# A change to a kernel

A Trainium2 kernel in raw Bass. Each change is traced through the code before it is run; then its result is given, and at the end why.

## The inputs

From the reference program:

~~~python
D_MODEL = 2048
BATCH = 1
SEQ = 512
DEPTH = 1
PLE_DIM = 256
D_CONV = D_MODEL // 2
CONV_K = 3
D_REC = D_MODEL // 2
HG_HEAD_DIM = 128
HG_HEADS = D_REC // HG_HEAD_DIM
HG_VDIM = D_REC // HG_HEADS
CHUNK = 64
EPS = 1e-6
LB_FLOOR = 1e-30
IN_SPLITS = [D_CONV, D_CONV, D_CONV, D_CONV,
             D_REC, D_REC, D_REC, D_REC,
             D_MODEL, D_MODEL]
IN_COLS = sum(IN_SPLITS)
ATTN_WIDTH = D_MODEL // 2
HEAD_DIM_ATTN = 128
N_HEADS_ATTN = ATTN_WIDTH // HEAD_DIM_ATTN
DILATION_PATTERNS = ((128, 1), (512, 4), (2048, 16))
RET_WIDTH = D_MODEL // 2
N_HEADS_RET = 4
RET_V_DIM = RET_WIDTH // N_HEADS_RET
RET_QK_DIM = RET_V_DIM // 2
RET_CHUNK = 128
MIX_WIDTH = ATTN_WIDTH + RET_WIDTH
IN_SPLIT_SIZES = (ATTN_WIDTH, ATTN_WIDTH, ATTN_WIDTH, ATTN_WIDTH,
                  N_HEADS_RET * RET_QK_DIM, N_HEADS_RET * RET_QK_DIM, RET_WIDTH, RET_WIDTH)
IN_PROJ_WIDTH = sum(IN_SPLIT_SIZES)
NORM_EPS = 1e-6
MASK_VALUE = -1e30
_drawn_inputs = setup_inputs
def setup_inputs(seed=0):
    out = dict(first_inputs(seed))
    for name, value in second_inputs(seed + 1).items():
        if name != "x":
            out[name + "_2"] = value
    return out
def setup_inputs(seed=0):
    import zlib
    import numpy as np
    out = dict(_drawn_inputs(seed))
    spreads = {}
    factors = {'norm_mix_g': 3.964,
     'hg_norm_g': 8.0,
     'ple_norm_g': 8.0,
     'final_norm_g': 2.703,
     'norm_gain_2': 8.0,
     'b_ada_2': 3.572,
     'final_gain_2': 2.844}
    for name, (base, spread) in spreads.items():
        noise = np.random.default_rng([zlib.crc32(name.encode()), seed]).standard_normal(out[name].shape)
        drawn = base * np.exp(spread * noise) if base else spread * noise
        out[name] = __import__('jax').numpy.asarray(drawn.astype(out[name].dtype))
    for name, factor in factors.items():
        out[name] = (out[name] * factor).astype(out[name].dtype)
    return out
~~~

## The kernel

This version passes the check below. Parts that the changes do not touch are left out, as marked.

~~~python
from collections import deque
import numpy as np
import concourse.bass as bass
from concourse import mybir
F32 = mybir.dt.float32
F32R = mybir.dt.float32r
F16 = mybir.dt.float16
U16 = mybir.dt.uint16
ALU = mybir.AluOpType
ACT = mybir.ActivationFunctionType
S = 512
D = 2048
# ... lines 13 to 15 left out
TOEP = 896
# ... lines 17 to 29 left out
class Signal:
    def __init__(self, nc, name, by=1):
        self.sem, self.by, self.n, self.at = nc.alloc_semaphore(name), by, 0, {}
    def step(self, *events):
        self.n += self.by
        for e in events:
            assert e not in self.at, e
            self.at[e] = self.n
        return self.by
class Engine:
    def __init__(self, e):
        self.e, self.met, self.table = e, {}, None
    def wait_ge(self, signal, value):
        if self.met.get(signal, 0) < value:
            self.e.wait_ge(signal.sem, value)
            self.met[signal] = value
# ... lines 46 to 79 left out
def idle(n):
    for _ in range(n):
        yield
class Turns:
    def __init__(self):
        self.chores, self.specials, self.pace, self.owed = deque(), deque(), 1.0, 0.0
# ... lines 86 to 96 left out
    def rest(self, n):
        if self.specials:
            self.specials.appendleft(idle(n))
    def finish(self, queue):
        while queue:
            yield from self.piece(queue)
class Feed:
    def __init__(self, part):
        self.part, self.n = part, 0
# ... lines 106 to 110 left out
def _plan():
# ... lines 112 to 115 left out
    for half in range(2):
        for name, c in (("fl", fl), ("q", q), ("iv", iv), ("cg", cg), ("xa", xa), ("bg", bg), ("za", za)):
            add((name, half), "w_in", 0, 16, c + 512 * half)
    for half in range(2):
# ... lines 120 to 132 left out
    qa, ka, va, zat, qr, kr, vr, zr = 0, 1024, 2048, 3072, 4096, 4608, 5120, 6144
# ... lines 134 to 150 left out
HALF = [slice(0, 256), slice(256, 512)]
# ... lines 152 to 162 left out
def build(nc, xT, pT, vec, logits, cst, masks, ident, w_in, w_a, w_b, w_o, w_gate, w_proj,
# ... lines 164 to 166 left out
    T, A, V, G, Y = (Engine(e) for e in (nc.tensor, nc.scalar, nc.vector, nc.gpsimd, nc.sync))
    base = 16512
    def sb(name, shape, dt, at):
        return nc.alloc_sbuf_tensor_at(name, [128] + shape, dt, offset=base + at)
# ... lines 171 to 177 left out
    ONES = ONES_R[:, :].bitcast(F32)
    ONE0 = sb("ONE0", [128], F32, 73728 + 10 * 2048)
    IDN = sb("IDN", [128], F32, C0 + 512)
    MASK = sb("MASK", [8, 128], U16, C0 + 1024)
    VV = sb("V", [NVEC], F32, C0 + 3072)
# ... lines 183 to 185 left out
    W0 = C0 + 3680 + 4 * NVEC
# ... lines 187 to 193 left out
    bank = [nc.alloc_psum_tensor(f"bank{i}", [128, 512], F32) for i in range(8)]
    dense = Signal(nc, "dense_matmuls")
    side = Signal(nc, "side_matmuls")
    hi = Signal(nc, "weights_hi")
    lo = Signal(nc, "weights_lo")
    xhi = Signal(nc, "operand_hi")
    xlo = Signal(nc, "operand_lo")
    ev_a = Signal(nc, "bank_read_by_act")
    ev_d = Signal(nc, "bank_read_by_dve")
    act = Signal(nc, "act_work")
    dve = Signal(nc, "dve_work")
    pool = Signal(nc, "pool_work")
    raw = [Signal(nc, f"raw{i}", 16) for i in range(NRAW)]
    ld = {name: Signal(nc, f"load_{name}", 16) for name in
          ("vec", "log", "idn", "msk", "x0", "x1", "x2", "x4", "x7", "x11", "w0", "xt0", "xt1", "xt2", "xt3", "p", "cst",
# ... lines 209 to 214 stand in the diff
    shared = [False]
    def take(n, low, high):
        got = [b for b in age if shared[0] or low <= b < high][:n]
        for b in got:
            age.remove(b)
            age.append(b)
        return got
    def special_bank(key, by, event):
        b = take(1, NDENSE, 8)[0]
        banks[key] = b
        was, held[b] = held[b], (by, event)
        return bank[b], was
    def free_by(name):
        return ev_a if name[0] in ("iv", "cg", "ga", "gb", "proj", "gate", "kr", "vr", "qa", "ka", "va") else ev_d
    pe_turns, act_turns, dve_turns, sp_turns = Turns(), Turns(), Turns(), Turns()
    def pe_dense(name, xh, xl, ready, swap=False, kmap=None, fed=False, cols=slice(0, 512)):
        nk = NK[name]
        mine = take(4, 0, NDENSE)
        banks[name] = mine
# ... lines 234 to 236 left out
        for k in range(nk):
# ... lines 238 to 245 left out
            for q, i, parts in work:
# ... lines 247 to 255 left out
                for j in parts:
# ... lines 257 to 267 left out
                    ins = nc.tensor.matmul(bank[b][:, cols], l, r[:, cols], start=first, stop=final)
                    done = [(name, i)] * (j == 2 and q == nk - 1)
                    done += [("unit", n)] * (j == 2 and k % 2 == 1 and (q, i) == work[-1][:2])
                    if done:
                        ins.then_inc(dense.sem, dense.step(*done))
# ... lines 273 to 276 left out
    def act_dense(name, feed=None, ahead=2):
        for k in range(NK[name]):
            n = FIRST[name] + k // 2
            while made["hi"] < hi_upto(n, k):
                m = made["hi"]
                made["hi"] += 1
                if m == 0:
                    yield from feed.upto(1)
                    A.wait_ge(ld["w0"], (yield ld["w0"], 0))
                    nc.scalar.copy(WH[:, 0, 0], RAW[:, 0, 0]).then_inc(hi.sem, hi.step("first"))
                    A.wait_ge(raw[0], (yield raw[0], 0))
                    nc.scalar.copy(WH[:, 0, 1], RAW[:, 0, 1]).then_inc(hi.sem, hi.step(0))
# ... lines 289 to 292 left out
                nc.scalar.copy(WH[:, m % NSPL], RAW[:, m % NRAW]).then_inc(hi.sem, hi.step(m))
# ... lines 294 to 298 left out
    def dve_dense(name, feed=None, ahead=2):
        for k in range(NK[name]):
            n = FIRST[name] + k // 2
            while made["lo"] < lo_upto(n, k):
# ... lines 303 to 314 left out
                nc.vector.tensor_tensor(WL[:, m % NSPL], RAW[:, m % NRAW], WH[:, m % NSPL].bitcast(F32),
                                        ALU.subtract).then_inc(lo.sem, lo.step(m))
# ... lines 317 to 334 left out
    def load_unit():
# ... lines 336 to 338 left out
        if m >= NRAW:
            Y.wait_ge(lo, (yield lo, m - NRAW))
            if 0 <= m - NRAW - FIRST["qr", 0] < 8:
                Y.wait_ge(dve, (yield dve, ("bq", 2 * (m - NRAW - FIRST["qr", 0]) + 1)))
        nc.sync.dma_start(RAW[:, m % NRAW], weights[w][row:row + 256, col:col + 512]
                          .rearrange("(k p) n -> p k n", p=128)
                          ).then_inc(raw[m % NRAW].sem, raw[m % NRAW].step(m))
    def sp_dense(name):
        for k in range(NK[name]):
# ... lines 348 to 353 stand in the diff
        if event:
            ins.then_inc(side.sem, side.step(event))
    def ones_sum2(out, high, low, event):
        nc.tensor.matmul(out[:, :], ONES_R[:, :], high, start=True, stop=False)
        nc.tensor.matmul(out[:, :], ONES_R[:, :], low, start=False, stop=True
                         ).then_inc(side.sem, side.step(event))
    def rsqrt_act(key, m, y):
# ... lines 361 to 364 left out
        nc.scalar.activation(y, y, ACT.Exp, scale=-0.5).then_inc(act.sem, act.step((key, "y")))
    def rsqrt_dve(key, scale, m, y, t):
        yield from mean_dve(key, scale, m)
        yield from root_dve(key, m, y, t)
    def mean_dve(key, scale, m, eps=EPS):
# ... lines 370 to 395 left out
    VN = sb("VN", [4, 512], F32, W0 + 24576)
# ... lines 397 to 404 left out
    AT = sb("AT", [512], F32, W0 + 86272)
    KT = sb("KT", [3, 128], F32, W0 + 88320)
    ST = sb("ST", [3, 128], F32, W0 + 89856)
    KEYS = sb("KEYS", [512], F32, W0 + 91392)
    TMP = sb("TMP", [2, 512], F32, W0 + 94464)
    ATD = AT[:, :].rearrange("p (c x) -> p c x", x=128)
    CH = [slice(128 * c, 128 * c + 128) for c in range(4)]
    def feed_raw_act():
        A.wait_ge(ld["vec"], (yield ld["vec"], 0))
# ... lines 414 to 426 left out
                nc.scalar.dma_start(IDN[:, :], ident).then_inc(ld["idn"].sem, ld["idn"].step(0))
# ... lines 428 to 484 left out
    def norm0_pe():
        b, was = special_bank("r0", dve, ("r0", "m"))
# ... lines 487 to 620 left out
    QUERIES = XX[:, 1]
# ... lines 622 to 625 left out
    def hgrn_pe(i, hh):
        half = hh // 4
        kk, q = KK[:, i], Q[:, i]
        def product_bank(levels):
            b, was = special_bank(("prod", hh, levels[0]), dve, ("take", hh, levels[-1]))
# ... lines 631 to 645 left out
        def within_tiles(lev, b, at):
            h = 1 << (lev - 1)
            T.wait_ge(dve, (yield dve, ("xl", hh, lev)))
            for n in range(16):
# ... lines 650 to 652 left out
                ins = nc.tensor.matmul(b[y:y + 32, c].rearrange("p (n x) -> p n x", x=h), t,
# ... lines 654 to 662 left out
        def across_halves(b):
            T.wait_ge(dve, (yield dve, ("xl", hh, 7)))
            x = level_rows(7)
            for n in range(8):
                c, p = n // 2, n % 2
                ins = tile_product(b, 64 * (c % 2) + 32 * p, 64 + 64 * (c // 2),
                                   x[:, 64 * n - 32 * p:64 * n - 32 * p + 32], x[:, 128 * c + 64:128 * c + 128])
            return ins
        def keys_by_token(b):
            T.wait_ge(dve, (yield dve, ("keys", hh)))
            T.wait_ge(ld["idn"], (yield ld["idn"], 0))
            for c in range(3):
                ins = nc.tensor.transpose(b[:, CH[c]], KEYS[:, CH[c]], IDN[:, :])
            ins.then_inc(side.sem, side.step(("kt", hh)))
        def chunk_sums(b):
# ... lines 678 to 680 left out
            for c in range(3):
                ins = nc.tensor.matmul(b[:, CH[c]], KT[:, c], VN[:, c, 128 * i:128 * i + 128], start=True, stop=True)
            ins.then_inc(side.sem, side.step(("sums", hh)))
# ... lines 684 to 689 left out
        ins = yield from within_tiles(3, b, 256)
# ... lines 691 to 698 left out
        ins = yield from across_halves(b)
# ... lines 700 to 702 left out
        b, was = special_bank(("kt", hh), act, ("kt", hh))
# ... lines 704 to 707 left out
        b, was = special_bank(("sums", hh), dve, ("state", hh, 2))
# ... lines 709 to 712 left out
        b, was = special_bank(("av", hh), dve, ("o", hh))
        T.wait_ge(was[0], (yield was))
        b2, was = special_bank(("hn", hh), dve, (("hn", hh), "m"))
# ... lines 716 to 719 left out
        for c in range(4):
            ins = nc.tensor.matmul(b[:, CH[c]], VN[:, c, 128 * i:128 * i + 128], AT[:, CH[c]],
# ... lines 722 to 725 left out
                ins.then_inc(side.sem, side.step(("av", hh)))
# ... lines 727 to 734 left out
        half = hh // 4
# ... lines 736 to 761 left out
                                 ).then_inc(act.sem, act.step(("low", hh, lev)))
# ... lines 763 to 769 left out
                             ).then_inc(act.sem, act.step(("low", hh, 8)))
# ... lines 771 to 791 left out
    def hgrn_dve(i, hh):
        half = hh // 4
        lf, kk, q, r = LF[:, i], KK[:, i], Q[:, i], RR[:, :]
        def take_diagonal():
# ... lines 796 to 802 left out
            for y in range(0, 128, 32):
# ... lines 804 to 806 left out
                ins = nc.vector.copy_predicated(ATD[rows, :, rows], msk, src)
            ins.then_inc(dve.sem, dve.step(("take", hh, 0)))
        def take_within(lev):
            h = 1 << (lev - 1)
            at = 256 if lev in (3, 5) else 0
# ... lines 812 to 817 left out
        def take_across(lev):
# ... lines 819 to 822 left out
            for odd in range(2):
                for p in range(2):
                    if lev == 6:
                        y, rows, cols, at = 64 * p + 32 * odd, slice(64 * p, 64 * p + 32), 64 * p + 32, 0
                    else:
                        y, rows, cols, at = 64 * odd + 32 * p, slice(32 * p, 32 * p + 32), 64, 64
                    src = b[y:y + 32, at:at + 2 * w].rearrange("p (c t) -> p c t", c=2)
                    dst = ATD[rows, odd::2, cols:cols + w]
                    ins = nc.vector.tensor_copy(dst, src)
# ... lines 832 to 1036 left out
    BQ = sb("BQ", [512], F32, W0 + 98688)
# ... lines 1038 to 1079 left out
    def feed_xg_dve():
        V.wait_ge(dve, (yield dve, "gf"))
        for k in range(16):
            V.wait_ge(xhi, (yield xhi, ("xg", k)))
            nc.vector.scalar_tensor_tensor(
                out=XL[:, k], in0=X1[:, k], scalar=GF[:, k:k + 1], in1=XH[:, k].bitcast(F32),
                op0=ALU.mult, op1=ALU.subtract).then_inc(xlo.sem, xlo.step(("xg", k)))
# ... lines 1087 to 1131 left out
    def spill_sp():
        for k in range(16):
            if k % 4 == 3:
                Y.wait_ge(dve, (yield dve, ("x3", k)))
# ... lines 1136 to 1138 left out
    YY = sb("Y", [16, 512], F32, W0 + 32768)
    V2 = sb("V2", [4, 1024], F32, W0)
    KB = sb("KB", [4, 512], F32, W0)
    VB = sb("VB", [4, 512], F32, W0 + 8192)
    KA0 = sb("KA0", [4, 512], F32, W0 + 16384)
    VA0 = sb("VA0", [4, 512], F32, W0 + 24576)
    PT = sb("PT", [4, 512], F32, W0 + 65536)
    PL2 = sb("PL2", [4, 512], F32R, W0 + 65536)
    YR = sb("YR", [16, 512], F32R, W0 + 32768)
    VR = sb("VR", [4, 1024], F32R, W0)
    KR = [sb("KR0", [4, 512], F32R, W0 + 16384), sb("KR1", [4, 512], F32R, W0)]
    VAR = [sb("VR0", [4, 512], F32R, W0 + 24576), sb("VR1", [4, 512], F32R, W0 + 8192)]
# ... lines 1151 to 1156 stand in the diff
    CM = sb("CM", [3, TOEP], F16, W0 + 93184)
    LG = SM[:, 80:88]
    L8 = SM[:, 88:96]
    TQ = sb("TQ", [2, 512], F32R, W0 + 81408)
    SS = sb("SS", [8], F32, W0 + 98560)
    TP = TN[:, 0:2].rearrange("p a b -> p (a b)")[:, 0:TOEP]
    QH = sb("QH", [512], F32R, W0 + 98816)
    KH = sb("KH", [512], F32R, C0 + 1024)
    def kv(h):
        return (KB, VB) if h > 3 else (KA0, VA0)
    def qk(x):
        kind, n = x
        return (YY[:, 8 + 2 * n], YY[:, 9 + 2 * n]) if kind == "r" else (YY[:, n], kv(n)[0][:, n % 4])
# ... lines 1170 to 1175 left out
    HEADS = [("r", r) for r in range(4)] + [("h", h) for h in range(8)]
    NEXT = dict(zip(HEADS, HEADS[1:]))
    EARLIER = dict(zip(HEADS[1:], HEADS))
    def high_act(x):
        kind, n = x
        q, k = qk(x)
        if kind == "r":
            A.wait_ge(act, (yield act, ("q_r", n)))
        else:
            A.wait_ge(ev_a, (yield ev_a, (("qa", n // 4), n % 4)))
        A.wait_ge(ev_a, (yield ev_a, (("kr", 0), n) if kind == "r" else (("ka", n // 4), n % 4)))
        if x in EARLIER:
            A.wait_ge(side, (yield side, scores_of(EARLIER[x])))
        nc.scalar.copy(QH[:, :], q).then_inc(act.sem, act.step((x, "qh")))
        nc.scalar.copy(KH[:, :], k).then_inc(act.sem, act.step((x, "kh")))
# ... lines 1191 to 1199 left out
    def three(b, high, low, right_high, right_low, start=True, stop=True):
        nc.tensor.matmul(b, high, right_high, start=start, stop=False)
        nc.tensor.matmul(b, high, right_low, start=False, stop=False)
        return nc.tensor.matmul(b, low, right_high, start=False, stop=stop)
    def prob_high(kind, n):
        if kind == "r":
            return PR0[:, :] if n < 2 else VR[:, :, 0:512]
        return (TR if n < 4 else PR0)[:, :]
    def retention_pe(r, left):
        for c in range(4):
            if c == 0:
                yield
            b, was = special_bank(("rs", r, c), dve, ("rp", r, c))
            T.wait_ge(was[0], (yield was))
# ... lines 1214 to 1219 left out
        for u in range(2):
            b, was = special_bank(("rv", r, u), act, ("ry", r, u))
            T.wait_ge(was[0], (yield was))
            T.wait_ge(act, (yield act, ("rvh", r, u)))
            T.wait_ge(dve, (yield dve, ("rvl", r, u)))
            for c in range(4):
                T.wait_ge(act, (yield act, ("rph", r, c)))
                T.wait_ge(dve, (yield dve, ("rpl", r, c)))
                ins = three(b[:, :], TR[:, 2 + u, 128 * c:128 * c + 128],
# ... lines 1229 to 1231 left out
                    ins.then_inc(side.sem, side.step(("rv", r, u)))
            yield
        yield
        b, was = special_bank(("rn", r), dve, (("rn", r), "m"))
# ... lines 1236 to 1242 left out
    def retention_act(r, left):
# ... lines 1244 to 1254 left out
                             ).then_inc(act.sem, act.step(("rey", r)))
# ... lines 1256 to 1267 left out
        for u in range(2):
            A.wait_ge(side, (yield side, ("rv", r, u)))
# ... lines 1270 to 1279 left out
        nc.scalar.copy(TQ[:, 1], TN[:, 0]).then_inc(act.sem, act.step(("rsqh", r)))
# ... lines 1281 to 1284 left out
    def retention_dve(r, left):
# ... lines 1286 to 1288 left out
        nc.vector.tensor_tensor(TB[:, :], TB[:, :], CM[:, 0], ALU.mult).then_inc(dve.sem, dve.step(("rt0", r)))
        V.wait_ge(act, (yield act, ("rey", r)))
        nc.vector.tensor_tensor(TP, TP, CM[:, 1], ALU.mult).then_inc(dve.sem, dve.step(("rt1", r)))
        V.wait_ge(dve, (yield dve, ("rt1", r)))
        nc.vector.tensor_tensor(TB[:, :], TB[:, :], TP, ALU.add).then_inc(dve.sem, dve.step(("rtb", r)))
# ... lines 1294 to 1300 left out
        def low(c):
            V.wait_ge(act, (yield act, ("rph", r, c)))
            nc.vector.tensor_tensor(PL2[:, c], PT[:, c], prob_high("r", r)[:, c].bitcast(F32), ALU.subtract
                                    ).then_inc(dve.sem, dve.step(("rpl", r, c)))
        for c in range(4):
# ... lines 1306 to 1308 left out
            if r:
                V.wait_ge(side, (yield side, ("rv", r - 1, 1)))
# ... lines 1311 to 1322 left out
        nc.vector.tensor_tensor(TQ[:, 0], TN[:, 0], TQ[:, 1].bitcast(F32), ALU.subtract
                                ).then_inc(dve.sem, dve.step(("rsql", r)))
        yield
        yield from low_dve(NEXT["r", r])
        yield
        yield from rsqrt_dve(("rn", r), 1.0 / 256, TN[:, 2], TN[:, 3], TN[:, 0])
        V.wait_ge(dve, (yield dve, (("rn", r), "r")))
        for u in range(2):
            nc.vector.tensor_tensor(YY[:, 8 + 2 * r + u], YY[:, 8 + 2 * r + u], TN[:, 3], ALU.mult
                                    ).then_inc(dve.sem, dve.step(("y", 8 + 2 * r + u),
# ... lines 1333 to 1339 stand in the diff
            T.wait_ge(was[0], (yield was))
            T.wait_ge(act, (yield act, (("h", h), "kh")))
            T.wait_ge(dve, (yield dve, (("h", h), "kl")))
# ... lines 1343 to 1379 stand in the diff
            st = SS[:, 4 * (i % 2):4 * (i % 2) + 4]
            A.wait_ge(dve, (yield dve, ("aneg", h, i)))
# ... lines 1382 to 1407 stand in the diff
                    A.wait_ge(ev_a, (yield ev_a, (("va", h // 4), c)))
# ... lines 1409 to 1421 stand in the diff
        def soft(i):
            P, st = PP[:, i % 2], SS[:, 4 * (i % 2):4 * (i % 2) + 4]
# ... lines 1424 to 1486 stand in the diff
    G2 = sb("G2", [4, 512], F32, W0 + 75776)
    N2 = sb("N2", [3, 512], F32, W0 + 83968)
    ov = out.rearrange("(k p) s -> p k s", p=128)
    ZNEXT = {8: 12, 12: 0, 0: 4}
    ZBASE = (8, 12, 0, 4)
    def y_made(k):
        return (dve, ("y", k)) if k >= 8 else (act, ("ay", k))
    def z_rest_dve(zb):
        for i in range(4):
            V.wait_ge(act, (yield act, ("zsig", zb + i)))
            V.wait_ge(ev_d, (yield ev_d, (("z", zb), i)))
            nc.vector.tensor_tensor(YY[:, zb + i], YY[:, zb + i], TZ[:, i], ALU.mult
                                    ).then_inc(dve.sem, dve.step(("gated", zb + i)))
            yield
    def feed_y_act():
        for k in KORDER:
            A.wait_ge(dve, (yield dve, ("gated", k)))
            A.wait_ge(dense, (yield dense, ("unit", FIRST["z", 4] + k // 2)))
            nc.scalar.copy(XH[:, k], YY[:, k]).then_inc(xhi.sem, xhi.step(("y", k)))
# ... lines 1506 to 1513 left out
    def pe():
        shared[0] = True
        turns = pe_turns
# ... lines 1517 to 1522 left out
        for half in range(2):
# ... lines 1524 to 1552 left out
        for g in range(4):
            yield from pe_dense(("proj", g), PH, PL, "p")
            if g == 0:
                b, was = special_bank("r_ple", dve, ("r_ple", "m"))
                T.wait_ge(was[0], (yield was))
                T.wait_ge(pool, (yield pool, ("acc1", 15)))
                ones_sum(b, AC[:, 0], ("r_ple", "sum"))
                turns.specials.append(idle(16))
# ... lines 1561 to 1563 left out
        yield from pe_dense(("qr", 0), XH, XL, "xg")
        yield from turns.finish(turns.specials)
        yield from pe_dense(("kr", 0), XH, XL, "h2")
        shared[0] = False
        for half in range(2):
            yield from pe_dense(("vr", half), XH, XL, "h2", swap=True)
        left = set(range(4))
        for r in range(4):
# ... lines 1572 to 1585 stand in the diff
                yield from turns.piece(turns.specials)
            if zb == 4:
                yield from turns.finish(turns.specials)
        shared[0] = True
        for b in (7, 6):
            age.remove(b)
            age.insert(2, b)
# ... lines 1593 to 1595 left out
        turns.specials.append(idle(2))
# ... lines 1597 to 1599 left out
    def second_norm_pe():
# ... lines 1601 to 1606 left out
        for n, key in enumerate(keys[:2]):
            b, was = taken[n]
            T.wait_ge(was[0], (yield was))
# ... lines 1610 to 1614 left out
        b, was = taken[2]
        T.wait_ge(was[0], (yield was))
        T.wait_ge(dve, (yield dve, ("bq", 15)))
        for i in range(4):
            t = slice(128 * i, 128 * i + 128)
            ins = nc.tensor.matmul(b[:, t], BQ[:, t], ONES, start=True, stop=True)
        ins.then_inc(side.sem, side.step("bias"))
        yield
    def out_norm_pe(h):
        b, was = special_bank(("r_out", h), dve, ("r_out", h, "m"))
        T.wait_ge(was[0], (yield was))
        T.wait_ge(pool, (yield pool, ("acc3", 11)))
        nc.tensor.matmul(b[:, HALF[h]], ONES, A2[:, HALF[h]], start=True, stop=False)
        for i in range(4):
            T.wait_ge(act, (yield act, ("sq3", 12 + i, h)))
            ins = nc.tensor.matmul(b[:, HALF[h]], ONES, G2[:, i, HALF[h]], start=False, stop=i == 3)
            if i == 3:
                ins.then_inc(side.sem, side.step(("r_out", h, "sum")))
    def act_program():
        turns = act_turns
        A.use(LNEXP)
        nc.scalar.dma_start(VV[:, :], vec).then_inc(ld["vec"].sem, ld["vec"].step(0))
# ... lines 1637 to 1639 left out
        for half in range(2):
# ... lines 1641 to 1745 left out
        for g in range(4):
# ... lines 1747 to 1764 left out
            for i in range(4):
                A.wait_ge(dve, (yield dve, ("x2", 12 + i)))
                for u in range(2):
                    if i > 1:
                        A.wait_ge(dve, (yield dve, ("acc2", 10 + i, u)))
                    nc.scalar.activation(SQ2[:, 2 + 2 * u + i % 2], X1[:, 12 + i], ACT.Square,
                                         scale=vcol("fin_g", 12 + i) if u else 1.0
# ... lines 1772 to 1785 left out
        A.wait_ge(ld["log"], (yield ld["log"], 0))
# ... lines 1787 to 1789 left out
        nc.scalar.activation(L8, L8, ACT.Exp, scale=-1.0).then_inc(act.sem, act.step("lg1"))
        A.wait_ge(act, (yield act, "lg1"))
        nc.scalar.activation(L8, L8, ACT.Ln, bias=1.0).then_inc(act.sem, act.step("lg2"))
        for half in range(2):
            yield from act_dense(("vr", half))
            A.wait_ge(spilled, (yield spilled, 15))
            for i in range(4):
                A.wait_ge(dense, (yield dense, (("vr", half), i)))
                nc.scalar.copy(V2[:, i, 512 * half:512 * half + 512], bank[banks["vr", half][i]][:, :]
                               ).then_inc(ev_a.sem, ev_a.step((("vr", half), i)))
        left = set(range(4))
        for r in range(4):
            turns.specials.append(retention_act(r, left))
        heads = set(range(8))
        for half in range(2):
            K, Vt = (KB, VB) if half else (KA0, VA0)
            yield from act_dense(("qa", half))
            for i in range(4):
                A.wait_ge(dense, (yield dense, (("qa", half), i)))
                nc.scalar.activation(YY[:, 4 * half + i], bank[banks["qa", half][i]][:, :], ACT.Copy, scale=SCALE
                                     ).then_inc(ev_a.sem, ev_a.step((("qa", half), i)))
            while half and left:
                yield from turns.piece(turns.specials)
            for name, dst in (("ka", K), ("va", Vt)):
# ... lines 1814 to 1824 stand in the diff
                turns.chores.append(rows_of(y_feed["act"], 7))
            yield from act_dense(("z", zb))
            while zb < 8 and any(zb <= h < zb + 4 for h in heads):
                yield from turns.piece(turns.specials)
            if zb == 4:
                yield from turns.finish(turns.specials)
                turns.chores.clear()
            A.wait_ge(dve, (yield dve, ("y", 15)))
            A.wait_ge(side, (yield side, ("ao", 3)))
# ... lines 1834 to 1842 left out
        for g in range(3):
            yield from act_dense(("out", g), y_feed["act"])
            if g == 0:
                A.wait_ge(side, (yield side, ("ao", 7)))
# ... lines 1847 to 1870 left out
    def squares_act(g):
        for j in range(4 * g, 4 * g + 4):
            A.wait_ge(dve, (yield dve, ("x2", j)))
            for u in range(2):
                scale = vcol("fin_g", j) if u else 1.0
# ... lines 1876 to 1928 left out
    def out_sp(h):
        if h == 0:
            yield from idle(7)
        for k in range(0, 16, 2):
            last = k + (k >= 12)
# ... lines 1934 to 1982 left out
    def dve_program():
        turns = dve_turns
# ... lines 1985 to 1991 left out
        for half in range(2):
# ... lines 1993 to 2066 left out
        for g in range(4):
# ... lines 2068 to 2073 left out
            for i in range(4):
                j = 4 * g + i
                V.wait_ge(dense, (yield dense, (("wo", g), i)))
                V.wait_ge(ld[f"xt{g}"], (yield ld[f"xt{g}"], 0))
# ... lines 2078 to 2119 left out
        nc.vector.scalar_tensor_tensor(out=LG, in0=LOGI[:, :], scalar=0.0, in1=L8, op0=ALU.min, op1=ALU.subtract
                                       ).then_inc(dve.sem, dve.step("lg"))
        for half in range(2):
            yield from dve_dense(("vr", half))
        left = set(range(4))
        for r in range(4):
            turns.specials.append(retention_dve(r, left))
        heads = set(range(8))
        for half in range(2):
            yield from dve_dense(("qa", half))
            while half and left:
                yield from turns.piece(turns.specials)
            yield from dve_dense(("ka", half))
# ... lines 2133 to 2138 stand in the diff
                turns.chores.append(rows_of(y_feed["dve"], 7))
            yield from dve_dense(("z", zb))
            while zb < 8 and any(zb <= h < zb + 4 for h in heads):
                yield from turns.piece(turns.specials)
            if zb == 4:
                yield from turns.finish(turns.specials)
                turns.chores.clear()
            for i in range(4):
# ... lines 2147 to 2149 left out
                nc.vector.tensor_tensor(YY[:, k], YY[:, k], bank[banks["z", zb][i]][:, :], ALU.mult
# ... lines 2151 to 2154 left out
        for g in range(5):
            yield from dve_dense(("out", g), y_feed["dve"])
            c = HALF[g - 3] if g > 2 else slice(0, 512)
            for i in range(4):
                j = 4 * min(g, 3) + i
                V.wait_ge(dense, (yield dense, (("out", g), i)))
                V.wait_ge(ld[f"x3_{min(g, 3)}"], (yield ld[f"x3_{min(g, 3)}"], 0))
# ... lines 2162 to 2168 left out
    def pool_program():
# ... lines 2170 to 2172 left out
        for hh in range(8):
            if hh:
                G.wait_ge(act, (yield act, ("low", hh - 1, 8)))
# ... lines 2176 to 2192 left out
        nc.gpsimd.dma_start(CT[:, :, :], cst[:, 0:2 * TOEP].rearrange("p (a b) -> p a b", a=2)
                            ).then_inc(ld["cst"].sem, ld["cst"].step("first"))
        nc.gpsimd.dma_start(CM[:, :, :], cst[:, 2 * TOEP:].rearrange("p (a b) -> p a b", a=3)
                            ).then_inc(ld["cst"].sem, ld["cst"].step(0))
# ... lines 2197 to 2202 left out
    def sp():
        turns = sp_turns
# ... lines 2205 to 2220 left out
        for half in range(2):
# ... lines 2222 to 2238 left out
        Y.wait_ge(dense, (yield dense, (("wb", 3), 3)))
# ... lines 2240 to 2247 left out
        yield from sp_dense(("wo", 0))
        yield from turns.finish(turns.chores)
        Y.wait_ge(xlo, (yield xlo, ("o", 7)))
        nc.sync.dma_start(PR[:, :, :], pT.rearrange("(k p) s -> p k s", p=128)
                          ).then_inc(ld["p"].sem, ld["p"].step(0))
        for g in range(1, 4):
            yield from sp_dense(("wo", g))
        for name in ("proj", "gate"):
            for g in range(4):
                yield from sp_dense((name, g))
        yield from sp_dense(("qr", 0))
        turns.specials.append(idle(6))
# ... lines 2260 to 2269 stand in the diff
            nc.sync.dma_start(X3[:, 4 * i:4 * i + 4], x3_dram[:, 4 * i:4 * i + 4]
                              ).then_inc(ld[f"x3_{i}"].sem, ld[f"x3_{i}"].step(0))
        for g in range(4):
            yield from sp_dense(("out", g))
        turns.specials.append(out_sp(0))
        yield from sp_dense(("out", 4))
        yield from turns.finish(turns.specials)
        yield from to_end(out_sp(1))
        Y.wait_ge(stored, stored.n)
        Y.wait_ge(spilled, spilled.n)
    write_out({"pe": pe(), "act": act_program(), "dve": dve_program(), "pool": pool_program(), "sp": sp()})
    assert made == {"hi": len(UNITS), "lo": len(UNITS), "load": len(UNITS)}, made
def constants():
# ... lines 2283 to 2285 left out
    cst = np.concatenate([np.maximum(d, 0), np.maximum(-d, 0), d >= 0, d <= 0, count], 1).astype(np.float16)
# ... lines 2287 to 2291 left out
    return cst, np.concatenate(masks, 1).astype(np.uint16), np.eye(128, dtype=np.float32)
def kernel(**inputs):
# ... lines 2294 to 2302 left out
    cst, masks, ident = constants()
# ... lines 2304 to 2319 left out
~~~

## The check

Each version is built for the chip and then run in the instruction-level simulator with its race detector on. The run must end, and the outputs must be finite and agree with the reference within bounds. A version can fail by a data race, a semaphore race, a deadlock, NaN or inf, wrong values, a read of memory that it has not written, or a refusal by the build. The simulator fills memory that was never written with NaN and refuses most reads of bytes that still belong to an earlier tile.

## Change 1, to the kernel above

~~~diff
--- before.py
+++ after.py
@@ -209,6 +209,7 @@
            "ada0", "ada1", "ada2", "c", "x3_0", "x3_1", "x3_2", "x3_3")}
     stored = Signal(nc, "out_stored", 16)
     spilled = Signal(nc, "x3_spilled", 16)
+    turned = Signal(nc, "probabilities_turned", 16)
     age = list(range(8))
     held = {b: None for b in range(8)}
     banks = {}
@@ -348,6 +349,8 @@
             n = FIRST[name] + k // 2
             while made["load"] < load_upto(n, k):
                 yield from load_unit()
+            if name[0] == "z" and k == 15:
+                sp_turns.rest(2)
             yield from sp_turns.after_step()
     def ones_sum(out, src, event=None, start=True, stop=True):
         ins = nc.tensor.matmul(out[:, :], ONES, src, start=start, stop=stop)
@@ -1151,6 +1154,10 @@
     TR = sb("TR", [4, 512], F32R, W0 + 81408)
     PR0 = sb("PR0", [4, 512], F32R, W0 + 16384)
     PP = sb("PP", [2, 512], F32, W0 + 73728)
+    ZT = [[sb(f"ZT{part}{u}", [16, 2, 32], F32, W0 + at) for u, at in enumerate((91392, last))]
+          for part, last in enumerate((12288, 24576))]
+    PTQ = PT[:, :, :].rearrange("p c (i x) -> p (c i) x", i=4)
+    PLQ = PL2[:, :, :].rearrange("p c (i x) -> p (c i) x", i=4)
     TB = sb("TB", [TOEP], F32, W0 + 77824)
     TN = sb("TN", [4, 512], F32, W0 + 81408)
     CT = sb("CT", [2, TOEP], F16, W0 + 89600)
@@ -1333,7 +1340,7 @@
                                                                  *([("rout", r)] if u else [])))
         left.discard(r)
         yield
-    def attention_pe(h, K, Vt, left):
+    def attention_pe(h, left):
         half, j = h // 4, h % 4
         def scores(i):
             b, was = special_bank(("as", h, i), dve, ("amax", h, i))
@@ -1343,37 +1350,32 @@
             t = slice(128 * i, 128 * i + 128)
             three(b[:, :], QH[:, t], YR[:, h, t], KH[:, :], KR[half][:, j]
                   ).then_inc(side.sem, side.step(("as", h, i)))
-        yield from scores(0)
-        yield
-        yield
-        for i in range(4):
-            if i < 3:
-                yield from scores(i + 1)
-            yield
-            b, was = special_bank(("at", h, i), dve, ("apl", h, i))
-            T.wait_ge(was[0], (yield was))
-            T.wait_ge(act, (yield act, ("an", h, i)))
-            T.wait_ge(ld["idn"], (yield ld["idn"], 0))
-            for c in range(4):
-                ins = nc.tensor.transpose(b[:, 128 * c:128 * c + 128], PP[:, i % 2, 128 * c:128 * c + 128],
-                                          IDN[:, :])
-                if c == 3:
-                    ins.then_inc(side.sem, side.step(("at", h, i)))
-            yield
+        for i in range(4):
+            yield from scores(i)
+            yield
+            if i == 1 and h:
+                yield from values_pe(h - 1)
+                left.discard(h - 1)
+            yield
+        yield from idle(4)
+    def values_pe(h):
+        half, j = h // 4, h % 4
         b, was = special_bank(("av", 8 + h), act, ("ay", h))
         T.wait_ge(was[0], (yield was))
         T.wait_ge(act, (yield act, ("avh", h)))
         T.wait_ge(dve, (yield dve, ("avl", h)))
-        T.wait_ge(act, (yield act, ("apt", h, 3)))
-        T.wait_ge(dve, (yield dve, ("apl", h, 3)))
+        T.wait_ge(act, (yield act, ("apt", h, 1)))
+        T.wait_ge(dve, (yield dve, ("apl", h, 1)))
         for c in range(4):
             ins = three(b[:, :], KR[half][:, j, 128 * c:128 * c + 128],
                         VAR[half][:, c, 128 * j:128 * j + 128], prob_high("h", h)[:, c], PL2[:, c],
                         start=c == 0, stop=c == 3)
             if c == 3:
                 ins.then_inc(side.sem, side.step(("ao", h)))
-        yield
-        left.discard(h)
+    def last_values_pe(left):
+        yield from idle(3)
+        yield from values_pe(7)
+        left.discard(7)
         yield
     def attention_act(h, left):
         def soft(i):
@@ -1382,26 +1384,13 @@
             A.use(LNEXP)
             nc.scalar.activation(PP[:, i % 2], PP[:, i % 2], ACT.Exp, bias=st[:, 1:2]
                                  ).then_inc(act.sem, act.step(("aexp", h, i)))
-        yield
-        yield from soft(0)
+        if h:
+            yield from turned_act(h - 1, 1)
         yield
         for i in range(4):
             st = SS[:, 4 * (i % 2):4 * (i % 2) + 4]
-            A.wait_ge(dve, (yield dve, ("arec", h, i)))
-            nc.scalar.activation(PP[:, i % 2], PP[:, i % 2], ACT.Copy, scale=st[:, 3:4]
-                                 ).then_inc(act.sem, act.step(("an", h, i)))
-            yield
-            A.wait_ge(side, (yield side, ("at", h, i)))
-            if h:
-                A.wait_ge(side, (yield side, ("ao", h - 1)))
-            else:
-                A.wait_ge(dve, (yield dve, ("rout", 3)))
-            nc.scalar.copy(prob_high("h", h)[:, :, 128 * i:128 * i + 128],
-                           bank[banks["at", h, i]][:, :].rearrange("p (c t) -> p c t", c=4)
-                           ).then_inc(act.sem, act.step(("apt", h, i)))
-            if i < 3:
-                yield from soft(i + 1)
-            if i == 2:
+            yield from soft(i)
+            if i == 3:
                 Vt = kv(h)[1]
                 A.wait_ge(side, (yield side, ("as", h, 3)))
                 for c in range(4):
@@ -1409,13 +1398,37 @@
                 nc.scalar.copy(KR[h // 4][:, h % 4].rearrange("p (c t) -> p c t", c=4),
                                Vt[:, :, 128 * (h % 4):128 * (h % 4) + 128]
                                ).then_inc(act.sem, act.step(("avh", h)))
-            if i == 3 and h < 7:
-                yield from high_act(NEXT["h", h])
-            yield
-        yield
+            yield
+            A.wait_ge(dve, (yield dve, ("arec", h, i)))
+            nc.scalar.activation(PP[:, i % 2], PP[:, i % 2], ACT.Copy, scale=st[:, 3:4]
+                                 ).then_inc(act.sem, act.step(("an", h, i)))
+            if i == 1 and h:
+                yield from values_act(h - 1)
+                left.discard(h - 1)
+            yield
+        if h < 7:
+            yield from high_act(NEXT["h", h])
+        yield from turned_act(h, 0)
+        yield
+        yield from idle(2)
+    def turned_act(h, u):
+        A.wait_ge(turned, (yield turned, (h, u)))
+        if h:
+            A.wait_ge(side, (yield side, ("ao", h - 1)))
+        else:
+            A.wait_ge(dve, (yield dve, ("rout", 3)))
+        nc.scalar.copy(prob_high("h", h).rearrange("p c (i x) -> p (c i) x", i=4)[:, :, 64 * u:64 * u + 64],
+                       PTQ[:, :, 64 * u:64 * u + 64]).then_inc(act.sem, act.step(("apt", h, u)))
+    def values_act(h):
         A.wait_ge(side, (yield side, ("ao", h)))
-        nc.scalar.copy(YY[:, h], bank[banks["av", 8 + h]][:, :]).then_inc(act.sem, act.step(("ay", h)))
-        left.discard(h)
+        nc.scalar.copy(YY[:, h].rearrange("p (t i x) -> p i t x", t=4, i=4),
+                       bank[banks["av", 8 + h]][:, :].rearrange("p (i t x) -> p i t x", i=4, t=4)
+                       ).then_inc(act.sem, act.step(("ay", h)))
+    def last_values_act(left):
+        yield from turned_act(7, 1)
+        yield from idle(4)
+        yield from values_act(7)
+        left.discard(7)
         yield
     def attention_dve(h, left):
         sl = -float(2.0 ** -(h + 1))
@@ -1424,63 +1437,95 @@
             V.wait_ge(side, (yield side, ("as", h, i)))
             V.wait_ge(dve, (yield dve, ("atb", h)))
             if i > 1:
-                V.wait_ge(side, (yield side, ("at", h, i - 2)))
+                V.wait_ge(dve, (yield dve, ("atr", h, i - 2)))
             elif h:
-                V.wait_ge(side, (yield side, ("at", h - 1, i + 2)))
+                V.wait_ge(dve, (yield dve, ("atr", h - 1, i + 2)))
             nc.vector.tensor_tensor_reduce(P, bank[banks["as", h, i]][:, :], TB[:, 384 - 128 * i:896 - 128 * i],
                                            1.0, -3e38, ALU.add, ALU.max, st[:, 0:1]
                                            ).then_inc(dve.sem, dve.step(("amax", h, i)))
             V.wait_ge(dve, (yield dve, ("amax", h, i)))
             nc.vector.tensor_scalar(st[:, 1:2], st[:, 0:1], -1.0, None, ALU.mult
                                     ).then_inc(dve.sem, dve.step(("aneg", h, i)))
-        def low(i):
-            t = slice(128 * i, 128 * i + 128)
-            V.wait_ge(act, (yield act, ("apt", h, i)))
-            nc.vector.tensor_tensor(PL2[:, :, t], bank[banks["at", h, i]][:, :].rearrange("p (c t) -> p c t", c=4),
-                                    prob_high("h", h)[:, :, t].bitcast(F32), ALU.subtract
-                                    ).then_inc(dve.sem, dve.step(("apl", h, i)))
-        V.wait_ge(ld["cst"], (yield ld["cst"], 0))
+        def sums(i):
+            P, st = PP[:, i % 2], SS[:, 4 * (i % 2):4 * (i % 2) + 4]
+            V.wait_ge(act, (yield act, ("aexp", h, i)))
+            nc.vector.tensor_tensor_reduce(P, P, CM[:, 2, 384 - 128 * i:896 - 128 * i], 1.0, 0.0, ALU.mult, ALU.add,
+                                           st[:, 2:3]).then_inc(dve.sem, dve.step(("asum", h, i)))
+            V.wait_ge(dve, (yield dve, ("asum", h, i)))
+            nc.vector.reciprocal(st[:, 3:4], st[:, 2:3]).then_inc(dve.sem, dve.step(("arec", h, i)))
+        def turn(i):
+            u = i // 2
+            V.wait_ge(act, (yield act, ("an", h, i)))
+            if h:
+                V.wait_ge(turned, (yield turned, (h - 1, u)))
+            elif u:
+                V.wait_ge(side, (yield side, ("rv", 3, 1)))
+            else:
+                V.wait_ge(dve, (yield dve, "distance"))
+            if h == 4 and u:
+                V.wait_ge(side, (yield side, ("ao", 3)))
+            nc.vector.transpose(ZT[h // 4][u][:, :, i % 2], PP[:, i % 2].rearrange("p (b x) -> p b x", x=32)
+                                ).then_inc(dve.sem, dve.step(("atr", h, i)))
         if h == 0:
+            V.wait_ge(ld["cst"], (yield ld["cst"], 0))
+            V.wait_ge(act, (yield act, ("rey", 3)))
+            V.wait_ge(dve, (yield dve, ("rt1", 3)))
+            nc.vector.tensor_tensor(CT[:, 0], CT[:, 0], CT[:, 1], ALU.add).then_inc(dve.sem, dve.step("distance"))
             V.wait_ge(dve, (yield dve, ("rp", 3, 3)))
         else:
             V.wait_ge(dve, (yield dve, ("amax", h - 1, 3)))
         nc.vector.tensor_scalar(TB[:, :], CM[:, 2], 0.0, -1e30, ALU.is_equal, ALU.mult
                                 ).then_inc(dve.sem, dve.step(("atb0", h)))
         V.wait_ge(dve, (yield dve, ("atb0", h)))
+        V.wait_ge(dve, (yield dve, "distance"))
         nc.vector.scalar_tensor_tensor(out=TB[:, :], in0=CT[:, 0], scalar=sl, in1=TB[:, :], op0=ALU.mult,
-                                       op1=ALU.add).then_inc(dve.sem, dve.step(("atb1", h)))
-        V.wait_ge(dve, (yield dve, ("atb1", h)))
-        nc.vector.scalar_tensor_tensor(out=TB[:, :], in0=CT[:, 1], scalar=sl, in1=TB[:, :], op0=ALU.mult,
                                        op1=ALU.add).then_inc(dve.sem, dve.step(("atb", h)))
         yield
-        yield from soft(0)
-        yield
-        for i in range(4):
-            P, st = PP[:, i % 2], SS[:, 4 * (i % 2):4 * (i % 2) + 4]
-            V.wait_ge(act, (yield act, ("aexp", h, i)))
-            nc.vector.tensor_tensor_reduce(P, P, CM[:, 2, 384 - 128 * i:896 - 128 * i], 1.0, 0.0, ALU.mult, ALU.add,
-                                           st[:, 2:3]).then_inc(dve.sem, dve.step(("asum", h, i)))
-            V.wait_ge(dve, (yield dve, ("asum", h, i)))
-            nc.vector.reciprocal(st[:, 3:4], st[:, 2:3]).then_inc(dve.sem, dve.step(("arec", h, i)))
+        for i in range(4):
+            yield from soft(i)
             if i:
-                yield from low(i - 1)
-            yield
-            if i < 3:
-                yield from soft(i + 1)
-            else:
-                Vt = kv(h)[1]
-                v = slice(128 * (h % 4), 128 * (h % 4) + 128)
-                V.wait_ge(act, (yield act, ("avh", h)))
-                nc.vector.tensor_tensor(VAR[h // 4][:, :, v], Vt[:, :, v],
-                                        KR[h // 4][:, h % 4].bitcast(F32).rearrange("p (c t) -> p c t", c=4), ALU.subtract
-                                        ).then_inc(dve.sem, dve.step(("avl", h)))
-            yield
-        yield from low(3)
+                yield from turn(i - 1)
+            elif h:
+                yield from turned_dve(h - 1, 1)
+            yield
+            yield from sums(i)
+            yield
+        yield from turn(3)
+        Vt = kv(h)[1]
+        v = slice(128 * (h % 4), 128 * (h % 4) + 128)
+        V.wait_ge(act, (yield act, ("avh", h)))
+        nc.vector.tensor_tensor(VAR[h // 4][:, :, v], Vt[:, :, v],
+                                KR[h // 4][:, h % 4].bitcast(F32).rearrange("p (c t) -> p c t", c=4), ALU.subtract
+                                ).then_inc(dve.sem, dve.step(("avl", h)))
+        yield
         if h < 7:
             yield from low_dve(NEXT["h", h])
+        yield from turned_dve(h, 0)
         yield
         left.discard(h)
         yield
+    def turned_dve(h, u):
+        V.wait_ge(act, (yield act, ("apt", h, u)))
+        nc.vector.tensor_tensor(PLQ[:, :, 64 * u:64 * u + 64], PTQ[:, :, 64 * u:64 * u + 64],
+                                prob_high("h", h).bitcast(F32).rearrange("p c (i x) -> p (c i) x", i=4)[:, :, 64 * u:64 * u + 64],
+                                ALU.subtract).then_inc(dve.sem, dve.step(("apl", h, u)))
+    def last_values_dve():
+        yield
+        yield from turned_dve(7, 1)
+        yield
+    def attention_sp(h):
+        for u in range(2):
+            yield from idle(3 if u else 5)
+            Y.wait_ge(dve, (yield dve, ("atr", h, 2 * u)))
+            Y.wait_ge(dve, (yield dve, ("atr", h, 2 * u + 1)))
+            Y.wait_ge(side, (yield side, ("ao", h - 1) if h else ("rv", 3, 1)))
+            for sj in range(4):
+                for ti in range(4):
+                    nc.sync.dma_start(PTQ[32 * sj:32 * sj + 32, ti:16:4, 64 * u:64 * u + 64],
+                                      ZT[h // 4][u][32 * ti:32 * ti + 32, sj:16:4].rearrange("p c t x -> p c (t x)")
+                                      ).then_inc(turned.sem, turned.step(*([(h, u)] if sj == ti == 3 else [])))
+            yield
+        yield from idle(2)
     TZ = sb("TZ", [4, 512], F32, W0 + 81408)
     X3 = sb("X3", [16, 512], F32, W0)
     A2 = sb("A2", [512], F32, W0 + 73728)
@@ -1572,14 +1617,14 @@
             turns.specials.append(retention_pe(r, left))
         heads = set(range(8))
         for half in range(2):
-            K, Vt = (KB, VB) if half else (KA0, VA0)
             yield from pe_dense(("qa", half), XH, XL, "h2")
             while half and left:
                 yield from turns.piece(turns.specials)
             yield from pe_dense(("ka", half), XH, XL, "h2")
             yield from pe_dense(("va", half), XH, XL, "h2", swap=True)
             for i in range(4):
-                turns.specials.append(attention_pe(4 * half + i, K, Vt, heads))
+                turns.specials.append(attention_pe(4 * half + i, heads))
+        turns.specials.append(last_values_pe(heads))
         for zb in ZBASE:
             yield from pe_dense(("z", zb), XH, XL, "h2")
             while zb < 8 and any(zb <= h < zb + 4 for h in heads):
@@ -1814,11 +1859,14 @@
                 yield from act_dense((name, half))
                 A.wait_ge(side, (yield side, ("rv", 3 if half else 1, 1)))
                 for i in range(4):
+                    if half and name == "va" and i == 2:
+                        A.wait_ge(turned, (yield turned, (3, 1)))
                     A.wait_ge(dense, (yield dense, ((name, half), i)))
                     nc.scalar.copy(dst[:, i], bank[banks[name, half][i]][:, :]
                                    ).then_inc(ev_a.sem, ev_a.step(((name, half), i)))
             for i in range(4):
                 turns.specials.append(attention_act(4 * half + i, heads))
+        turns.specials.append(last_values_act(heads))
         for zb in ZBASE:
             if zb == 4:
                 turns.chores.append(idle(5))
@@ -2133,6 +2181,7 @@
             yield from dve_dense(("va", half))
             for i in range(4):
                 turns.specials.append(attention_dve(4 * half + i, heads))
+        turns.specials.append(last_values_dve())
         for zb in ZBASE:
             if zb == 4:
                 turns.chores.append(idle(5))
@@ -2260,10 +2309,15 @@
         turns.specials.append(spill_sp())
         yield from sp_dense(("kr", 0))
         yield from turns.finish(turns.specials)
-        for name in ("vr", 0), ("vr", 1), ("qa", 0), ("ka", 0), ("va", 0), ("qa", 1), ("ka", 1), ("va", 1):
+        for name in ("vr", 0), ("vr", 1), ("qa", 0), ("ka", 0), ("va", 0):
+            yield from sp_dense(name)
+        for h in range(8):
+            turns.specials.append(attention_sp(h))
+        for name in ("qa", 1), ("ka", 1), ("va", 1):
             yield from sp_dense(name)
         for zb in ZBASE:
             yield from sp_dense(("z", zb))
+        yield from turns.finish(turns.specials)
         Y.wait_ge(side, (yield side, ("ao", 7)))
         Y.wait_ge(spilled, (yield spilled, 15))
         for i in range(4):
~~~

### Trace

**Step 1. The hunks in order.**
- New `turned`, step 16, one semaphore.
- `sp_dense` calls `sp_turns.rest(2)` at `k == 15` of each z.
- New `ZT[part][u]`, `[16,2,32]` F32, 4096 bytes, at W0+91392 (u=0) and W0+12288 or W0+24576 (u=1). `PTQ` and `PLQ` are views of PT and PL2, which share W0+65536.
- PE: the "at" transposes go; `values_pe(h-1)` runs inside head h after `scores(1)`.
- ACT: `turned_act` copies half of PT to `prob_high`; `values_act` permutes columns into YY.
- DVE: `turn(i)` transposes PP blocks into ZT; `turned_dve` makes the low part; CT[0] absorbs CT[1].
- SP: `attention_sp` sends 16 DMAs per (h,u) from ZT to PTQ.
- The last-head generators, the `turned` wait before `va` half 1 chunk 2, and the SP queueing order are new.

**Step 2. Does the new layout give the right numbers?** After the 32x32 transpose, ZT[32ti+k, 4c+sj, i%2, x] holds P_i[query 32ti+x, key 128c+32sj+k]. The DMA puts it at partition 32sj+k, block `ti:16:4` = 4c+ti, column 64u+32(i%2)+x. That is column 128ti+32i+x of chunk c, for query 128i+32ti+x. `values_act` reads the bank as (ti, i, x) and writes YY as (i, ti, x). The permutation is undone. For sj=3, ti=3 the blocks are 3,7,11,15 on both sides, and both shapes are [32,4,64]. The values are right.

**Step 3. Is the ZT u=0 memory free?** It covers W0+91392..95488. CT[1] is 91392..93184, CM[0] is 93184..94976, and CM[1] starts at 94976; CM[2] starts at 96768 and is untouched. The first turn waits on `"distance"`, which follows `("rey", 3)` and `("rt1", 3)`; rt0(3) completes before rt1(3) on the DVE count. The sum of the two clipped distances is a small integer, exact in fp16. The in-place add uses identical addresses. This overlap is ordered.

**Step 4. Is the ZT u=1 memory free?** For heads 0..3 it is 12288..16384, the last chunk of V2 and later VB[2], VB[3]. Head 0 waits `("rv", 3, 1)`. ACT waits `turned (3,1)` before writing VB[2]. For heads 4..7 it is 24576..28672, inside VR0, whose last reader is ao(3); `if h == 4 and u` waits for it. The required producers are named, provided the `turned` waits mean what they say.

**Step 5. PT, PL2 and the high part.** Batch (h,u) overwrites PT columns that also hold PL2 of head h-1. SP waits `("ao", h - 1)`, and PE issued that after `apt(h-1,1)` and `apl(h-1,1)`. DVE subtracts in place after ACT's copy signals apt. TR is taken after rout(3), PR0 after ao(3). PP is rewritten only after `atr(h, i-2)`, or `atr(h-1, i+2)` for the next head. These accesses are covered.

**Step 6. Can the waits form a circle?** PE, ACT, DVE and SP each show 12 yields per head: for ACT 1+8+1+2, for SP 5+1+3+1+2. Heads 0..3 take 48 turns; `qa`, `ka`, `va` of half 1 give 48 dense steps. ACT's wait on `turned (3,1)` after va needs an(3,3), about turn 45, and SP's second batch of head 3, about turn 46. The bodies of `after_step` and part of the retention are left out, so exact pacing cannot be confirmed; the printed counts fit. ao(3) falls in head 4's fourth turn, within z 8, before ACT waits for it. No cycle follows from the printed lines.

**Step 7. Operands.** DVE transpose goes SBUF to SBUF in 32x32 blocks, as the Trainium skill's Vector page describes; whether the builder accepts this strided F32 output the skill does not say. The DMAs split on dimension 0 only, and each run is 256 bytes.

**Step 8. What exactly does a wait on `turned` count?** `turned.step(*([(h, u)] if sj == ti == 3 else []))` adds 16 per DMA. So (0,0) is 256, (0,1) is 512, (1,0) is 768, (3,1) is 2048, (7,1) is 4096. Within one batch the total is sound, since all 16 DMAs must finish. The question is whether the next batch can be in flight while somebody waits for this one.

Take h=0. SP issues (0,0) after atr(0,0), atr(0,1), rv(3,1). It then yields and issues (0,1) after `Y.wait_ge(dve, ("atr", h, 2))`, `("atr", h, 3)` and again rv(3,1). Turn 2 for h=0 waits an(0,2) and rv(3,1); turn 3 waits an(0,3). On ACT, an(0,3) precedes `turned_act(0, 0)`. On DVE, atr(0,3) precedes `turned_dve(0, 0)`. So no printed dependency of batch (0,1) includes completion of (0,0).

The buffers do not force it either: u=0 and u=1 use different ZT tensors and different PT columns. Interleaved weight loads wait on `lo`, but SP's second batch sits near turn 9 or 10 and DVE's `turned_dve` near turn 11, so their printed positions do not supply the order.

**Step 9. Is queue order enough?** All DMAs come from `nc.sync`. The Trainium skill's DMA page states that completion is not FIFO per issuing engine, and that two DMAs in flight on one semaphore let a wait pass through the later one's early increments. Here ACT waits for 256 in `turned_act(0, 0)` while up to 256 further increments of (0,1) may arrive. If one engine's share of (0,0) lags, 256 can be reached from the other batch. The copy would then read unfilled PT.

A middle trip, h=3, is the same. Batch (3,1) needs atr(3,3) and ao(2). ao(2) implies turned(2,1)=1536, but not turned(3,0)=1792. The pair (3,0), (3,1) overlaps again; h=7 does the same at 3840 and 4096. Across heads the pair is different: (h+1,0) waits ao(h), hence apt(h,1), hence the full count, so that boundary is clean.

**Step 10. How does the surrounding code treat this?** `raw` has one Signal per slot, and `x3_0..x3_3` and `xt0..xt3` are separate. `spilled` is seen waited on only at event 15 or at its total, and `stored` at its total. `cst` carries two DMAs and its printed waits use event 0, the last. An intermediate wait beside later increments is seen only for `turned`. These observations do not prove the detector's rule, but they do not supply the missing order.

**Step 11. Weighing.** Layout, aliasing and handshakes close. The pacing is partly unseen. The finding is structural and met first at head 0: an intermediate `turned` wait can be satisfied by increments from two unordered batches. The forecast is a semaphore race. The remaining doubt is whether the checker treats DMAs of one queue as ordered, in which case the version would probably pass.

Verdict before the run: it fails with a semaphore race (chance of passing: 36 in 100).

### Result

The version failed with a semaphore race.

~~~text
SemaphoreRace: Activation (I-18154) waits for semaphore $142 probabilities_turned >= 256, which can be met by SP (I-18065) (incremented it to 16), SP (I-18066) (incremented it to 32), SP (I-18067) (incremented it to 48), SP (I-18068) (incremented it to 64), SP (I-18069) (incremented it to 80), SP (I-18070) (incremented it to 96), SP (I-18071) (incremented it to 112), SP (I-18072) (incremented it to 128), SP (I-18073) (incremented it to 144), SP (I-18074) (incremented it to 160), SP (I-18075) (incremented it to 176), SP (I-18076) (incremented it to 192), SP (I-18077) (incremented it to 208), SP (I-18078) (incremented it to 224), SP (I-18079) (incremented it to 240), SP (I-18080) (incremented it to 256) and also by SP (I-18067) (incremented it to 48), SP (I-18068) (incremented it to 64), SP (I-18069) (incremented it to 80), SP (I-18070) (incremented it to 96), SP (I-18071) (incremented it 
~~~

## Trying a fix

Step 9 found it: Activation I-18154 is the wait for 256 in `turned_act(0, 0)`; SP I-18065 to I-18080 are batch (0,0). The message is cut inside its alternative set, where batch (0,1) likely follows. One Signal per `u` separates them; `turn` and the `va` wait need it too.

~~~diff
--- before.py
+++ after.py
@@ -210,5 +210,5 @@
     stored = Signal(nc, "out_stored", 16)
     spilled = Signal(nc, "x3_spilled", 16)
-    turned = Signal(nc, "probabilities_turned", 16)
+    turned = [Signal(nc, f"probabilities_turned{u}", 16) for u in range(2)]
     age = list(range(8))
     held = {b: None for b in range(8)}
@@ -1413,5 +1413,5 @@
         yield from idle(2)
     def turned_act(h, u):
-        A.wait_ge(turned, (yield turned, (h, u)))
+        A.wait_ge(turned[u], (yield turned[u], (h, u)))
         if h:
             A.wait_ge(side, (yield side, ("ao", h - 1)))
@@ -1458,5 +1458,5 @@
             V.wait_ge(act, (yield act, ("an", h, i)))
             if h:
-                V.wait_ge(turned, (yield turned, (h - 1, u)))
+                V.wait_ge(turned[u], (yield turned[u], (h - 1, u)))
             elif u:
                 V.wait_ge(side, (yield side, ("rv", 3, 1)))
@@ -1524,5 +1524,5 @@
                     nc.sync.dma_start(PTQ[32 * sj:32 * sj + 32, ti:16:4, 64 * u:64 * u + 64],
                                       ZT[h // 4][u][32 * ti:32 * ti + 32, sj:16:4].rearrange("p c t x -> p c (t x)")
-                                      ).then_inc(turned.sem, turned.step(*([(h, u)] if sj == ti == 3 else [])))
+                                      ).then_inc(turned[u].sem, turned[u].step(*([(h, u)] if sj == ti == 3 else [])))
             yield
         yield from idle(2)
@@ -1861,5 +1861,5 @@
                 for i in range(4):
                     if half and name == "va" and i == 2:
-                        A.wait_ge(turned, (yield turned, (3, 1)))
+                        A.wait_ge(turned[1], (yield turned[1], (3, 1)))
                     A.wait_ge(dense, (yield dense, ((name, half), i)))
                     nc.scalar.copy(dst[:, i], bank[banks[name, half][i]][:, :]
~~~

Batch (h+1,u) waits for `("ao", h)`, which follows `apt(h,1)` and so Activation's waits for both batches of head h. DVE's wait in `turn` precedes the `atr` that releases the next batch on its semaphore. Each wait therefore counts only full batches, ordered one after another, up to 2048. One more semaphore is needed, and no wait is added, so no new circle arises. A data race or wrong value hidden by the first message remains the main risk. Chance of passing: 80 in 100.

The patched version passed the check.

The run confirms that, with one semaphore per `u`, the build, the race detector and the reference values are satisfied; the patched version was not run on a chip. The patch cures the fault: it adds no wait and keeps both half-batches free to overlap. It costs only one more semaphore. The indexed waits in `turn` and at the `va` copy were not tested apart. No other printed place asks for this mending.

## Why change 1 failed

The rule comes from the Trainium skill's DMA page: HWDGE completion is not FIFO per issuing engine, so two DMAs in flight on one semaphore can let a wait pass early. Before the change, the PE made these transposes and signalled each on `side`, so no DMA completion had to tell that the probabilities were turned.

A chip could meet the fault as well: the `nc.scalar.copy` could read PT before a lagging piece lands (not run).

The trace in hindsight. The forecast reached the real cause. Steps 8 and 9 decided it and hold, including the clean boundary between heads through `("ao", h)`. Recounted: 1536, 1792, 2048, 3840 and 4096 hold, as do 12 yields per head and turns 45 and 46. Step 6 rested on left-out pacing lines; the patched version keeps that pacing and ends, which settles it for the simulator. Step 7's doubt about the strided F32 transpose is settled for the build and the simulator in the same way. Step 11's doubt whether DMAs of one queue count as ordered is settled by the failure message: their completions do not.

To carry over. When DMA batches, from one queue or several, share a semaphore and a wait names an intermediate count, check that each later batch is issued only after something that implies the earlier batch's full count, or only after the wait itself. Otherwise add that order, or give batches that can be in flight together separate semaphores.
